# A change to a kernel

A Trainium2 kernel in raw Bass. Each change is traced through the code before it is run; then its result is given, and at the end why.

## The inputs

From the reference program:

~~~python
D_MODEL = 1024
BATCH = 1
SEQ = 512
DEPTH = 1
HEAD_DIM = 64
ATTN_HEADS = 8
ATTN_KV_HEADS = 2
ATTN_GROUP = ATTN_HEADS // ATTN_KV_HEADS
RET_HEADS = 8
ATTN_WIDTH = ATTN_HEADS * HEAD_DIM
KV_WIDTH = ATTN_KV_HEADS * HEAD_DIM
RET_WIDTH = RET_HEADS * HEAD_DIM
MIX_WIDTH = ATTN_WIDTH + RET_WIDTH
IN_PROJ = ATTN_WIDTH + 2 * KV_WIDTH + 4 * RET_WIDTH
WINDOW = 128
BLOCK = 128
RET_CHUNK = 128
ROPE_THETA = 10000.0
D_FF = -(-8 * D_MODEL // (3 * 256)) * 256
EPS = 1e-6
NEG_INF = -1e30
D_FF_2 = 2816
MLSTM_HEADS = 4
MLSTM_DQK = 128
MLSTM_DV = 256
MLSTM_CHUNK = 64
CONV_WIDTH = 4
FOX_HEADS = 16
FOX_DH = 64
FOX_BLOCK = 128
N_MOD = 9
MLSTM_QK = MLSTM_HEADS * MLSTM_DQK
MLSTM_V = MLSTM_HEADS * MLSTM_DV
FOX_W = FOX_HEADS * FOX_DH
MIX_SPLITS = (MLSTM_QK, MLSTM_QK, MLSTM_V, MLSTM_V, MLSTM_HEADS, MLSTM_HEADS, FOX_W, FOX_W, FOX_W, FOX_HEADS, D_MODEL, D_MODEL)
MIX_WIDTH_2 = 2 * MLSTM_QK + 2 * MLSTM_V + 2 * MLSTM_HEADS + 3 * FOX_W + FOX_HEADS + 2 * D_MODEL
def setup_inputs(seed=0):
    out = dict(first_inputs(seed))
    for name, value in second_inputs(seed + 1).items():
        if name != "x":
            out[name + "_2"] = value
    return out
def setup_inputs(seed=0):
    import zlib
    import numpy as np
    out = dict(_drawn_inputs(seed))
    spreads = {}
    factors = {'attn_norm_w': 2.814,
     'q_norm_w': 8.0,
     'k_norm_w': 8.0,
     'attn_sink': 8.0,
     'ret_norm_w': 6.735,
     'ffn_norm_w': 4.19,
     'b_ada_2': 4.579,
     'ffn1_norm_g_2': 8.0,
     'mix_norm_g_2': 8.0,
     'conv_b_2': 64.0,
     'mlstm_norm_g_2': 64.0,
     'fox_q_norm_g_2': 8.0,
     'fox_k_norm_g_2': 8.0,
     'ffn2_norm_g_2': 8.0,
     'conv_w_2': 8.0}
    for name, (base, spread) in spreads.items():
        noise = np.random.default_rng([zlib.crc32(name.encode()), seed]).standard_normal(out[name].shape)
        drawn = base * np.exp(spread * noise) if base else spread * noise
        out[name] = __import__('jax').numpy.asarray(drawn.astype(out[name].dtype))
    for name, factor in factors.items():
        out[name] = (out[name] * factor).astype(out[name].dtype)
    return out
~~~

## The kernel

This version passes the check below. Parts that the changes do not touch are left out, as marked.

~~~python
from contextlib import ExitStack
import numpy as np
import concourse.bass as bass
from concourse import mybir
F32 = mybir.dt.float32
F32R = mybir.dt.float32r
BF16 = mybir.dt.bfloat16
ALU = mybir.AluOpType
ACT = mybir.ActivationFunctionType
AX = mybir.AxisListType
P = 128
S = 512
# ... lines 13 to 17 left out
FC = FF // P
HALF = FC // 2
WC = KC * P
# ... lines 21 to 23 left out
AH = 8
# ... lines 25 to 35 left out
SLAB = {}
TILE = {}
_n = _q = 0
for _name, _count in (("att", N_ATT), ("ret", N_RET), ("out", N_OUT), ("ff0", N_FF), ("down0", N_DOWN),
                      ("ff1", N_FF), ("down1", N_DOWN), ("mlstm", N_MLSTM), ("fox", N_FOX),
                      ("merge", N_MERGE), ("out2", N_OUT), ("ff2", N_FF), ("down2", N_DOWN)):
    SLAB[_name], TILE[_name] = _n, _q
# ... lines 43 to 54 left out
PRIMED = ("act_lo", "ada_acc", "evac0", "evac1", "f_qk", "m_conv", "m_nMd", "m_qk", "m_turned", "m_values",
          "m_weighted", "m_gated", "m_y", "mg", "mg_lo", "norm_sum", "probs_scaled", "rope_out", "row_split", "ssum",
          "w_lo", "x_lo", "y_lo", "yb_lo", "z_lo")
def build(nc, x_in, cols_in, const_in, rel_in, w_in, wd_in, ada_in, c_in, gates_in, out):
    ctx = ExitStack()
    with ctx:
# ... lines 61 to 63 left out
        def sem(name):
            if name not in sems:
                sems[name] = ctx.enter_context(nc.semaphore(name))
            return sems[name]
# ... lines 68 to 70 left out
        xh = sb("xh", [P, KC, S], F32R)
        xl = sb("xl", [P, KC, S], F32R)
# ... lines 73 to 139 left out
        yah = sb("yah", [P, KC, S], F32R, mix)
        yal = sb("yal", [P, KC, S], F32R, mix)
# ... lines 142 to 177 left out
        fox = ExitStack()
        fraw = sb("fraw", [P, 2, S], F32, fox)
        fsq = sb("fsq", [P, 2, S], F32, fox)
        frs = sb("frs", [P, 2, S], F32, fox)
        fq = sb("fq", [P, 2, S], F32, fox)
        fk = sb("fk", [P, 2, S], F32, fox)
        fvraw = sb("fvraw", [P, S], F32, fox)
        fv = sb("fv", [P, NB, P], F32, fox)
        fprob = sb("fprob", [P, 2, S], F32, fox)
        fpT = sb("fpT", [P, 2, S], F32, fox)
        ybh = sb("ybh", [P, KC, S], F32R, fox)
        ybl = sb("ybl", [P, KC, S], F32R, fox)
        fox.close()
# ... lines 191 to 194 left out
        br = sb("br", [P, 2, S], F32, mix)
        mg = sb("mg", [P, 1, S], F32, mix)
        mix.close()
        bank = [ctx.enter_context(nc.psum_tensor(f"bank{i}", [P, S], F32)) for i in range(8)]
        proj = bank[0:2]
        def c1(name, i=0, rows=slice(0, P)):
            if isinstance(i, int):
                return col[rows, COL[name] + i:COL[name] + i + 1]
            return col[rows, bass.ds(i + COL[name], 1)]
# ... lines 204 to 210 stand in the diff
        def block_at(b):
            return slice(P, 3 * P) if b == 1 else slice(0, (b + 1) * P)
        RET_BESIDE = (((0, 0, 8),), ((1, 0, 6),), ((1, 6, 8), (2, 0, 4)), ((2, 4, 8),))
        QT = 1 + AH // 2
        def keys(b):
            return max(0, b - 1), min(NB - 1, b + 1)
        def halves(e):
            return slice(e * DH, e * DH + DH), slice(DH - e * DH, P - e * DH)
        def window(k):
            lo, hi = keys(k // 2)
            return (hi - lo + 1) * P
        SINK = 3 * P
        FIRST = {1: "ff0", 2: "ff1", 3: "mlstm", 4: "ff2"}
# ... lines 224 to 231 left out
        def _(sp):
            for name in PRIMED:
                sp.sem_inc(sem(name), 1)
            def load(n, s, src, width):
                if not isinstance(n, int) or n >= 2:
# ... lines 237 to 240 left out
            def load_wide(i, per, n0, k):
                n = n0 - downs_before(n0) + k
                src = w_in[n] if i is None else w_in[bass.ds(i * per + n, 1)].rearrange("a p n -> (a p) n")
                load(n0 + k if i is None else i * per + (n0 + k), (n0 + k) % 2, src, WC)
# ... lines 245 to 251 left out
            def down_loop(run, first=0):
                with sp.Fori(0, N_DOWN // 2 - first) as i:
                    for k in range(2):
                        load_down(run, i, 2 * first + k)
# ... lines 256 to 302 left out
            down_loop(1, first=1)
            wide_loop(SLAB["mlstm"], (SLAB["down2"] - SLAB["mlstm"]) // 2)
            down_loop(2)
            base = TILE["down2"] // 2
# ... lines 307 to 312 left out
        def _(pool):
# ... lines 314 to 319 left out
            def after_norm(r):
# ... lines 321 to 323 left out
                else:
                    pool.wait_ge(sem("w_lo"), primed(n + 5))
                    pool.wait_ge(sem("w_hi"), n + 6)
                    nc.gpsimd.tensor_tensor(wlo[:, 1, 0:WC], raw[:, 1, 0:WC], whi[:, 1, 0:WC].bitcast(F32),
                                            ALU.subtract).then_inc(sem("w_lo"), 1)
            pool.wait_ge(sem("w_lo"), primed(SLAB["out"] + 4))
            low_loop(SLAB["out"] + 4, SLAB["ff0"] - SLAB["out"] - 2, WC)
            after_norm(1)
            low_loop(SLAB["ff0"] + 6, N_FF - 6, WC)
            low_loop(SLAB["down0"], N_DOWN, DC)
            low_loop(SLAB["ff1"], 2, WC)
            after_norm(2)
            low_loop(SLAB["ff1"] + 6, N_FF - 6, WC)
            low_loop(SLAB["down1"], N_DOWN, DC)
            low_loop(SLAB["mlstm"], 2, WC)
            after_norm(3)
            low_loop(SLAB["mlstm"] + 6, SLAB["fox"] - SLAB["mlstm"] - 2, WC)
            pool.wait_ge(sem("w_lo"), primed(SLAB["merge"] + 2))
            low_loop(SLAB["merge"] + 2, SLAB["ff2"] - SLAB["merge"], WC)
            after_norm(4)
            low_loop(SLAB["ff2"] + 6, N_FF - 6, WC)
            low_loop(SLAB["down2"], N_DOWN, DC)
        @block.tensor
        def _(pe):
            def slab(n, s, b, uses, ih, il, chunks, first=True, last=True, ready=None, part=None):
                lo, hi = part or (0, len(chunks))
                if lo == 0:
                    pe.wait_ge(sem("w_lo"), primed(n + 1))
                if lo == 0 and first:
                    pe.wait_ge(sem(f"evac{b}"), primed(uses))
                for j in range(lo, hi):
                    k = chunks[j]
                    if ready:
                        pe.wait_ge(sem(ready[0]), primed(ready[1] + k + 1))
                    W = slice(j * P, j * P + P)
                    for a, (w, v) in enumerate(((whi, ih), (whi, il), (wlo, ih))):
                        mm = nc.tensor.matmul(proj[b][:], w[:, s, W], v[:, k, :], start=first and j == 0 and a == 0,
# ... lines 361 to 368 stand in the diff
                nc.tensor.matmul(bank[at][:], ones[:], ssum[:], start=True, stop=False, skip_group_check=True)
            def norm_sum_last(r, at=6):
                pe.wait_ge(sem("sq"), KC * (r + 1))
                nc.tensor.matmul(bank[at][:], ones[:], sqn[:, (KC - 1) % 2, :], start=False, stop=True,
                                 skip_group_check=True).then_inc(sem("norm_sum"), 1)
            def unscaled(r, hi, lo, dst, at, j, done, rows=P):
                for k in range(KC):
                    if j == 0:
                        pe.wait_ge(sem("z_lo"), primed(KC * r + k + 1))
                        if k == 2:
# ... lines 379 to 383 left out
                    if r > 1:
                        for a, w in enumerate((hi, lo)):
                            nc.tensor.matmul(bank[5][0:rows, at:at + 2], w(k), shs[:, r - 2, k, :], start=k == 0 and a == 0,
                                             stop=k == KC - 1 and a == 1, skip_group_check=True)
                    for a, (w, v) in enumerate(((hi, xh), (hi, xl), (lo, xh))):
# ... lines 389 to 397 left out
            def down(run):
                with pe.Fori(0, KC // 2) as i:
                    for s in range(2):
                        for f in range(2):
                            n = i * 4 + (SLAB[f"down{run}"] + 2 * s + f)
                            slab(n, f, s, i + (TILE[f"down{run}"] + s) // 2, acth, actl,
                                 range(f * HALF, f * HALF + HALF), first=f == 0, last=f == 1,
                                 ready=("act_lo", run * FC))
# ... lines 406 to 423 left out
            def win_scores(t, b, beside=lambda: None):
                lo, hi = keys(b)
# ... lines 426 to 432 left out
                C = slice(lo * P, (hi + 1) * P)
# ... lines 434 to 437 left out
                beside()
# ... lines 439 to 446 left out
            def win_turn(t, k):
# ... lines 448 to 450 left out
                elif isinstance(t, int) and t == 0:
                    pe.wait_ge(sem("rope_var"), QT)
                else:
                    pe.wait_ge(sem("rope_out"), primed(t * 2 + QT))
# ... lines 455 to 457 left out
            def win_values(t, b):
                lo, hi = keys(b)
# ... lines 460 to 465 left out
                for j in range(hi - lo + 1):
                    for e in range(2):
                        H = slice(e * DH, e * DH + DH)
                        mm = nc.tensor.matmul(bank[7][H, b * P:(b + 1) * P], vtok[:, lo + j, H], pT[:, e, j * P:(j + 1) * P],
                                              start=j == 0, stop=j == hi - lo, skip_group_check=True)
                mm.then_inc(sem("values"), 2)
            def ret_turn_keys(t):
                pe.wait_ge(sem("evac1"), primed(t * 2 + (TILE["ret"] // 2 + 1)))
                pe.wait_ge(sem("rope_out"), primed(t * 2 + QT))
                nc.tensor.matmul(bank[4][:], rot[:], rraw[:, 1, :], start=True, stop=True).then_inc(sem("rope_rot"), 1)
            def ret_keys_turn(t):
                pe.wait_ge(sem("rope_out"), primed(t * 2 + (QT + 2)))
# ... lines 478 to 513 left out
            def ret_sum(t):
                pe.wait_ge(sem("y_lo"), primed(t * 2 + 1))
                pe.wait_ge(sem("ret_sq"), t + 1)
                nc.tensor.matmul(bank[7][:], blk[:], rsq[:], start=True, stop=True).then_inc(sem("ret_ss"), 1)
            def mixing_step(t, more=True):
                for b in range(NB):
                    win_turn(t, 2 * b)
                    win_turn(t, 2 * b + 1)
                    if b == 0:
                        win_scores(t, 1)
                    elif b + 1 < NB:
                        win_scores(t, b + 1, beside=lambda: win_values(t, b - 1))
                    else:
                        win_values(t, NB - 2)
                    if b == 1:
# ... lines 529 to 536 stand in the diff
                            wide("ret", t, 4, j, part=(lo, hi))
                    if b == 2:
                        ret_turn_keys(t)
                win_values(t, NB - 1)
                ret_keys_turn(t)
                ret_scores()
                pe.wait_ge(sem("evac0"), primed(t * 2 + (TILE["ret"] // 2 + 2)))
                transpose_values(vraw, bank[4], "vT")
                wide("ret", t, 4, 3, part=(0, 5))
                ret_states(t)
                ret_inner(t)
                if more:
                    win_scores(t + 1, 0)
                wide("ret", t, 4, 3, part=(5, KC))
# ... lines 551 to 553 left out
            for p in range(N_ATT):
                if p == 0:
                    wide("att", 0, 2, 0, ready=("z_lo", 0))
                    continue
                if p == 2:
                    wide("att", 0, 2, p, part=(0, 2))
                    norm_sum(0, at=4)
                    norm_sum_last(0, at=4)
                    wide("att", 0, 2, p, part=(2, KC // 2))
                else:
                    wide("att", 0, 2, p, part=(0, KC // 2))
# ... lines 565 to 570 left out
                wide("att", 0, 2, p, part=(KC // 2, KC))
            wide("ret", 0, 4, 0, part=(0, 4))
# ... lines 573 to 576 left out
            mixing_step(AH // 2 - 1, more=False)
            for s, lo, hi in ((0, 0, 2), (0, 2, KC - 1), (1, 0, KC // 2), (0, KC - 1, KC), (1, KC // 2, KC)):
                if (s, lo) == (0, 2):
                    ret_sum(AH // 2 - 1)
                wide("out", 0, 2, s, ready=("y_lo", 0), ih=yh, il=yl, part=(lo, hi))
            with pe.Fori(0, N_OUT // 2 - 1) as i:
                for s in range(2):
                    wide("out", i, 2, s + 2, ih=yh, il=yl)
            def ff_slab(run, i, s):
                n = SLAB[f"ff{run}"] + s
                uses = (TILE[f"ff{run}"] + s) // 2 - (1 if s < 4 else 0)
                slab(i * 4 + n, s % 2, s % 2, i * 2 + uses, xh, xl, range(KC), ready=("x_lo", KC * (NORM[run] - 1)) if s == 2 else None)
# ... lines 589 to 610 left out
                for c in range(b, NB):
                    mm = nc.tensor.matmul(bank[4 + c][:, 0:DV + 1], sT[:, b % 2, (c - b) * P:(c - b + 1) * P], mv[:, b, :],
                                          start=b == 0, stop=b == c, skip_group_check=True)
                mm.then_inc(sem("m_values"), 1)
            def mlstm_turn_back(hd):
                pe.wait_ge(sem("m_scaled"), hd * NB + NB)
                for j in range(2):
                    for c in range(NB):
                        tr = nc.tensor.transpose(bank[2 + j][:, c * P:(c + 1) * P], hm[:, c, j * P:(j + 1) * P], ident[:])
                    tr.then_inc(sem("m_back"), 1)
# ... lines 621 to 627 stand in the diff
                    transpose_values(mvT[:, j, :], bank[2 + j], "m_turned")
                wide("mlstm", hd, 6, 5, part=(0, KC // 2))
                if first:
                    pe.wait_ge(sem("frow"), 1)
                    for b in range(NB):
                        tr = nc.tensor.transpose(bank[6][:, b * 96:(b + 1) * 96], mf[:, b * P:(b + 1) * P], ident[0:96, 0:96])
                    tr.then_inc(sem("m_cols"), 1)
                    pe.wait_ge(sem("sel_ready"), MH)
                    pe.wait_ge(sem("m_rows"), 3)
                nc.tensor.matmul(bank[4][:], head, msM[:], start=True, stop=True).then_inc(sem("m_bcast"), 1)
                wide("mlstm", hd, 6, 5, part=(KC // 2, KC))
# ... lines 639 to 642 left out
                if first:
# ... lines 644 to 649 left out
                wide("mlstm", hd, 6, 6)
                wide("mlstm", hd, 6, 7, part=(0, 6))
                mlstm_turn_back(hd)
                wide("mlstm", hd, 6, 7, part=(6, KC))
            slab(SLAB["mlstm"] + 1, 1, 1, (TILE["mlstm"] + 1) // 2, xh, xl, range(KC), ready=("x_lo", KC * 2))
            mlstm_head(0, first=True)
# ... lines 656 to 658 left out
            def fox_scores(t, tt, b, beside=lambda: None):
                W = (b + 1) * P
                C = block_at(b)
                pe.wait_ge(sem("probs"), t * 8 + (UA + (2 * b if b > 1 else 0)))
                if b == 0:
                    pe.wait_ge(sem("f_qk"), primed(t * 2 + 2))
                    pe.wait_ge(sem("f_sel"), t + 1)
                for e in range(2):
                    H = slice(e * DH, e * DH + DH)
                    nc.tensor.matmul(bank[2 + e][:, C], fq[H, tt, b * P:W], fk[H, tt, 0:W], start=True, stop=False,
                                     skip_group_check=True)
                for e in range(2):
                    H = slice(e * DH, e * DH + DH)
                    nc.tensor.matmul(bank[2 + e][:, C], selp[H, tt, :], fsp[H, 0:W], start=False, stop=False,
                                     skip_group_check=True)
                beside()
                for e in range(2):
                    nc.tensor.matmul(bank[2 + e][:, C.stop - P:C.stop], identb[:], leb[:], start=False, stop=True,
                                     skip_group_check=True).then_inc(sem("scores"), 1)
# ... lines 678 to 686 left out
            def fox_values(t, b):
                at = block_at(b).start
                pe.wait_ge(sem("pT_copied"), t * 8 + (UA + max(4, 2 * b + 2)))
                if b == 0:
                    pe.wait_ge(sem("f_v"), t + 1)
                    pe.wait_ge(sem("yb_lo"), primed(t))
                for j in range(b + 1):
                    for e in range(2):
                        H = slice(e * DH, e * DH + DH)
                        mm = nc.tensor.matmul(bank[7][H, b * P:(b + 1) * P], fv[:, j, H], fpT[:, e, at + j * P:at + (j + 1) * P],
                                              start=j == 0, stop=j == b, skip_group_check=True)
                mm.then_inc(sem("values"), 2)
            def fox_squares(i, s):
                for k in (s - 1, s):
                    pe.wait_ge(sem(f"evac{k % 2}"), primed(i * 3 + (TILE["fox"] + k) // 2 + 1))
# ... lines 702 to 706 left out
                                         skip_group_check=True).then_inc(sem("f_ss"), 1)
            def fox_turn_values(t, i, s):
                pe.wait_ge(sem(f"evac{s % 2}"), primed(i * 3 + (TILE["fox"] + s) // 2 + 1))
                transpose_values(fvraw, bank[4], "f_vT")
            def fox_pair(i, tt, more=True):
                t = i * 2 + tt
                s = 3 * tt + 4
                for b in range(1, NB):
                    for k in SHORT if b == 1 else (2 * b, 2 * b + 1):
                        fox_turn(t, k)
                    if b == 1:
# ... lines 718 to 726 stand in the diff
                        fox_values(t, 2)
# ... lines 728 to 737 stand in the diff
                            wide("merge", 0, 4, 1, ih=yah, il=yal, ready=("m_y", 0), part=(lo, hi))
                        else:
                            wide("merge", 0, 4, 2, part=(lo, hi))
                fox_values(t, NB - 1)
            wide("fox", 0, 6, 2, part=(0, 7))
            fox_squares(0, 1)
            fox_sums(1)
            wide("fox", 0, 6, 2, part=(7, KC))
            pe.wait_ge(sem("f_ln"), 1)
            wide("fox", 0, 6, 3, part=(0, 4))
            pe.wait_ge(sem("f_rows"), 4)
            pe.wait_ge(sem("m_gated"), primed(MH * 2))
# ... lines 750 to 755 stand in the diff
            fox_pair(FH // 4 - 1, 0)
            fox_pair(FH // 4 - 1, 1, more=False)
            wide("merge", 0, 4, 3, ih=ybh, il=ybl, ready=("yb_lo", 0))
            with pe.Fori(0, KC - 1) as m:
                wide("merge", m, 4, 4)
                wide("merge", m, 4, 5, ih=yah, il=yal)
                wide("merge", m, 4, 6)
                wide("merge", m, 4, 7, ih=ybh, il=ybl)
            with pe.Fori(0, N_OUT // 2) as i:
                for s in range(2):
                    wide("out2", i, 2, s, ih=mgh, il=mgl, ready=("mg_lo", 0))
# ... lines 767 to 769 left out
        def _(act):
            def split(i, per, n0, k, width):
                s = (n0 + k) % 2
                act.wait_ge(sem(f"raw_in{s}"), i * (8 * per) + ((n0 + k) // 2 * 16 + 16))
                if not isinstance(i, int) or i * per + n0 + k >= 2:
                    act.wait_ge(sem("mm_done"), i * per + (n0 + k - 1))
                nc.scalar.activation(whi[:, s, 0:width], raw[:, s, 0:width], ACT.Copy).then_inc(sem("w_hi"), 1)
            def width(name):
                return DC if name.startswith("down") else WC
            def steps(name, per, count, body, after=None, i0=0):
                def ahead_in(i, last):
                    def ahead(k):
                        if last and k >= per - 2:
                            if after:
                                split(0, 2, SLAB[after], k - (per - 2), width(after))
                        else:
                            split(i, per, SLAB[name] + i0 * per + 2, k, width(name))
# ... lines 787 to 800 left out
            def z_high(r, m, weight):
                nc.scalar.activation(chunk(xh, m), chunk(h, m), ACT.Identity, scale=weight(m)).then_inc(sem("z_hi"), 1)
            def norm(r, shift=None, splits={}):
                act.wait_ge(sem("norm_sum"), primed(r + 1))
                inverse_root("norm", r, bank[6][:], rstd[:], D)
                for c in range(KC):
                    if c in splits:
                        split(0, 2, SLAB[FIRST[r]] + 2, splits[c], WC)
# ... lines 809 to 811 left out
                    if shift is None:
                        nc.scalar.activation(xh[:, c, :], tmp[c % 3], ACT.Copy).then_inc(sem("x_hi"), 1)
                        continue
                    sh = modc[:, shift * KC + c:shift * KC + c + 1]
                    nc.scalar.activation(xh[:, c, :], tmp[c % 3], ACT.Identity, bias=sh).then_inc(sem("x_hi"), 1)
# ... lines 817 to 821 left out
            split(0, 2, 0, 0, WC)
# ... lines 823 to 826 left out
            split(0, 2, 0, 1, WC)
            def first_square(c):
                nc.scalar.activation(first_squares[c], chunk(h, c), ACT.Square).then_inc(sem("sq"), 1)
            def first_norm():
                act.wait_ge(sem("norm_sum"), primed(1))
                nc.scalar.activation(ssum[:], bank[4][:], ACT.Copy).then_inc(sem("sumx"), 1)
                inverse_root("norm", 0, bank[4][:], rstd[:], D)
            def rope_tile(p):
                matmuls(p + 1)
                act.wait_ge(sem("rope_out"), primed(max(p - 1, 0)))
                for e in range(2):
                    H, O = halves(e)
# ... lines 839 to 845 stand in the diff
                act.wait_ge(sem("rope_ln"), p + 1)
                nc.scalar.activation(rr[:], rr[:], ACT.Exp, scale=-0.5).then_inc(sem("rope_rstd"), 1)
            def win_exps(t, k):
                e = k % 2
                act.wait_ge(sem("negmax"), t * 8 + (k + 1))
                if k >= 2:
                    act.wait_ge(sem("pT_ready"), t * 8 + (k - 1))
                st = stat[:, e, :]
                W = window(k)
                nc.scalar.activation(prob[:, e, 0:W + 1], bank[2 + e][:, SINK - W:SINK + 1], ACT.Exp, bias=st[:, 1:2],
                                     accum_out=st[:, 2:3]).then_inc(sem("probs"), 1)
# ... lines 857 to 879 left out
            def mixing_step(t, more=True, tail=True):
                n = SLAB["ret"]
                for b in range(NB):
                    win_copy(t, 2 * b)
                    win_copy(t, 2 * b + 1)
                    if b + 1 < NB:
                        win_exps(t, 2 * b + 2)
                        win_exps(t, 2 * b + 3)
                    if b == 0 and tail:
                        ret_roots(t - 1)
                    if b == 1:
                        split(t, 4, n, 2, WC)
                    if b == 2:
                        split(t, 4, n, 3, WC)
# ... lines 894 to 896 left out
                split(t, 4, n, 4, WC)
                act.wait_ge(sem("vT"), t + 2)
                nc.scalar.activation(rvtok[:].rearrange("p b n -> p (b n)"), bank[4][:], ACT.Copy).then_inc(sem("vtok"), 1)
                if more:
                    win_exps(t + 1, 0)
                    win_exps(t + 1, 1)
                act.preload_act_table(ACT.Silu)
                act.wait_ge(sem("evac1"), primed(t * 2 + (TILE["ret"] // 2 + 2)))
# ... lines 905 to 907 left out
                split(t, 4, n, 5, WC)
                act.preload_act_table_set("natural_log_exp_and_others")
            act.wait_ge(sem("q_scale"), 1)
            for c in range(3):
                first_square(c)
            rope_tile(0)
            for c in range(3, KC):
                first_square(c)
            rope_tile(1)
# ... lines 917 to 924 stand in the diff
                    ret_key_decays()
# ... lines 926 to 935 stand in the diff
            mixing_step(0, tail=False)
            with act.Fori(0, AH // 2 - 2) as i:
                mixing_step(i + 1)
            mixing_step(AH // 2 - 1, more=False)
            ret_roots(AH // 2 - 1)
            def square_added(r, name, i, s, weight):
                act.wait_ge(sem(f"evac{s}"), primed(i + ((TILE[name] + s) // 2 + 1)))
                square_chunk(r, i * 2 + s, s)
                z_high(r, i * 2 + s, weight)
# ... lines 945 to 958 left out
            def ff_step(run, i0):
                def step(i, ahead):
                    for jj in range(2):
                        matmuls(i * 4 + (SLAB[f"ff{run}"] + 4 * i0 + 2 * jj + 1))
                        nc.scalar.activation(gsil[:, jj, :], proj[0][:], ACT.Silu).then_inc(sem("evac0"), 1)
# ... lines 964 to 966 left out
                        act.wait_ge(sem("evac1"), primed(i * 2 + (TILE[f"ff{run}"] // 2 + 2 * i0 + jj + 1)))
                        nc.scalar.activation(chunk(acth, j), aprod[:, jj, :], ACT.Copy).then_inc(sem("act_hi"), 1)
                return step
            def ff_first(run):
                n = SLAB[f"ff{run}"]
                split(0, 4, n + 2, 2, WC)
                act.wait_ge(sem("evac0"), primed(TILE[f"ff{run}"] // 2 + 1))
# ... lines 974 to 984 left out
                nc.scalar.activation(gsil[:, 1, :], proj[0][:], ACT.Silu).then_inc(sem("evac0"), 1)
                split(0, 4, n + 2, 3, WC)
                act.wait_ge(sem("evac1"), primed(TILE[f"ff{run}"] // 2 + 2))
# ... lines 988 to 994 left out
            def scale_of(r):
                if r == 1:
                    return lambda m: c1("ffn_norm", m)
                return lambda m: scl[:, bass.ds(m + (r - 2) * KC, 1)] if not isinstance(m, int) else scl[:, m + (r - 2) * KC:m + (r - 2) * KC + 1]
# ... lines 999 to 1005 left out
            steps("down1", 4, N_DOWN // 4, down_step(3, "down1", scale_of(3)), "mlstm")
# ... lines 1007 to 1011 left out
            def conv_tile(hd, j, i, s):
                matmuls(i * 6 + (SLAB["mlstm"] + s + 1))
# ... lines 1014 to 1016 left out
                split(i, 6, SLAB["mlstm"], s + 2, WC)
# ... lines 1018 to 1023 left out
            def mlstm_head(hd, more=True, first=False):
                n = SLAB["mlstm"]
                for j in range(2):
# ... lines 1027 to 1030 left out
                    split(hd, 6, n, j + 4, WC)
                if first:
# ... lines 1033 to 1046 left out
                if not first:
                    split(hd, 6, n, 6, WC)
# ... lines 1049 to 1052 left out
                if first:
# ... lines 1054 to 1062 left out
                if first:
                    split(hd, 6, n, 6, WC)
# ... lines 1065 to 1071 left out
                split(hd, 6, n, 7, WC)
# ... lines 1073 to 1075 left out
                act.wait_ge(sem("evac1"), primed(hd * 3 + (TILE["mlstm"] // 2 + 3)))
# ... lines 1077 to 1087 left out
                if more:
# ... lines 1089 to 1091 left out
                if more:
# ... lines 1093 to 1095 left out
                for j in range(2):
                    act.wait_ge(sem("m_gated"), primed(hd * 2 + (j + 1)))
                    nc.scalar.activation(chunk(yah, hd * 2 + j), hn[:, j, :], ACT.Copy).then_inc(sem("m_yhi"), 1)
            def fox_tile(p, i, s, j, later=False):
                matmuls(i * 6 + (SLAB["fox"] + s + 1))
# ... lines 1101 to 1109 left out
                if not later:
                    split(i, 6, SLAB["fox"], s + 2, WC)
# ... lines 1112 to 1117 left out
            mlstm_head(0, first=True)
            with act.Fori(0, MH - 2) as i:
                mlstm_head(i + 1)
            mlstm_head(MH - 1, more=False)
# ... lines 1122 to 1138 left out
            def fox_values(i, s):
                matmuls(i * 6 + (SLAB["fox"] + s + 1))
                nc.scalar.activation(fvraw[:], proj[s % 2][:], ACT.Identity,
                                     bias=c1("b_fox", i * 6 + s)).then_inc(sem(f"evac{s % 2}"), 1)
            def fox_log(p, s, j):
                act.wait_ge(sem("f_ss"), p * 4 + 4)
                nc.scalar.activation(frs[:, j, :], (bank[4], proj[s % 2])[j][:], ACT.Ln, scale=1.0 / DH,
                                     bias=epsc[:]).then_inc(sem("f_ln"), 1)
            def fox_root(p, j):
                act.wait_ge(sem("f_ln"), p * 2 + (2 - j))
                nc.scalar.activation(frs[:, j, :], frs[:, j, :], ACT.Exp, scale=-0.5).then_inc(sem("f_rstd"), 1)
            def merge_tile(j):
                matmuls(SLAB["merge"] + j + 1)
# ... lines 1152 to 1156 left out
                split(0, 4, SLAB["merge"], j + 2, WC)
            def fox_pair(i, tt, more=True):
                t = i * 2 + tt
                s = 3 * tt + 4
# ... lines 1161 to 1164 left out
                if more:
# ... lines 1166 to 1170 left out
                if more:
                    split(i, 6, SLAB["fox"], s + 1, WC)
# ... lines 1173 to 1178 left out
                if more:
                    fox_log(t + 1, s, 1)
                fox_exps(t, 7)
                if more:
# ... lines 1183 to 1185 left out
                    split(i, 6, SLAB["fox"], s + 3, WC)
                    fox_values(i, s + 1)
                for k in (6, 7):
                    fox_copy(t, k)
                if more:
# ... lines 1191 to 1200 left out
            fox_values(0, 2)
            split(0, 6, SLAB["fox"], 4, WC)
            for k in SHORT:
                fox_exps(0, k)
            with act.Fori(0, FH // 4 - 1) as i:
                for tt in range(2):
                    fox_pair(i, tt)
            fox_pair(FH // 4 - 1, 0)
            fox_pair(FH // 4 - 1, 1, more=False)
# ... lines 1210 to 1212 left out
            def merge_step(i, ahead):
                n = SLAB["merge"] + 4
                for j in range(2):
                    matmuls(i * 4 + (n + 2 * j + 1))
                    act.wait_ge(sem("evac1"), primed(i * 2 + (TILE["merge"] // 2 + j + 1)))
# ... lines 1218 to 1223 left out
            act.wait_ge(sem("evac0"), primed(TILE["merge"] // 2 + 2))
            for j in range(2):
                nc.scalar.activation(sg[:, j, :], sg[:, j, :], ACT.Sigmoid).then_inc(sem("mg_sig"), 1)
            matmuls(SLAB["merge"] + 4)
            split(0, 4, SLAB["merge"], 5, WC)
            merge_high(0)
            steps("merge", 4, KC - 1, merge_step, "out2", i0=1)
# ... lines 1231 to 1236 left out
        def _(dve):
# ... lines 1238 to 1240 left out
            def weight_low(i, per, n0, k):
                n = n0 + k
                dve.wait_ge(sem("w_lo"), primed(i * per + n))
                dve.wait_ge(sem("w_hi"), i * per + (n + 1))
                V.tensor_tensor(wlo[:, n % 2, 0:WC], raw[:, n % 2, 0:WC], whi[:, n % 2, 0:WC].bitcast(F32),
                                ALU.subtract).then_inc(sem("w_lo"), 1)
# ... lines 1247 to 1254 left out
            def z_low(r, m, weight):
                dve.wait_ge(sem("z_hi"), m + (KC * r + 1))
                V.scalar_tensor_tensor(chunk(xl, m), chunk(h, m), weight(m), chunk(xh, m).bitcast(F32), ALU.mult,
                                       ALU.subtract).then_inc(sem("z_lo"), 1)
            def norm(r, weight, shift=None, beside=None):
# ... lines 1260 to 1264 left out
                def low(c):
                    dve.wait_ge(sem("x_hi"), KC * (r - 1) + c + 1)
                    sh = 0.0 if shift is None else modc[:, shift * KC + c:shift * KC + c + 1]
                    V.scalar_tensor_tensor(xl[:, c, :], tmp[c % 3], sh, xh[:, c, :].bitcast(F32), ALU.add,
                                           ALU.subtract).then_inc(sem("x_lo"), 1)
                first = SLAB[FIRST[r]] + 2
# ... lines 1271 to 1273 left out
                for c in range(KC):
                    low(c)
                    if c == 0 and r != 3:
                        weight_low(0, 2, first, 0)
                    if c + 3 < KC:
                        scaled(c + 3)
                weight_low(0, 2, first, 0 if r == 3 else 1)
                if r == 3:
                    beside()
# ... lines 1283 to 1302 left out
            weight_low(0, 2, 0, 0)
# ... lines 1304 to 1307 left out
            V.tensor_tensor(wlo[:, 1, 0:WC], raw[:, 1, 0:WC], whi[:, 1, 0:WC].bitcast(F32), ALU.subtract).then_inc(sem("w_lo"), 1)
            dve.wait_ge(sem("sq"), 2)
            V.tensor_tensor(ssum[:], first_squares[0], first_squares[1], ALU.add).then_inc(sem("ssum"), 2)
            for c in range(2, KC - 1):
                if c == 3:
                    weight_low(0, 2, 0, 2)
# ... lines 1314 to 1325 left out
            def rope_part(p, slot, turned, part, turns):
                if part == 0:
                    dve.wait_ge(sem("rope_rot"), turns)
                    dve.wait_ge(sem("rope_out"), primed(p))
                    V.tensor_tensor(rt[:, 0, :], bank[turned][:], sin[:], ALU.mult).then_inc(sem("rope_part"), 1)
                else:
                    V.tensor_tensor(rt[:, 1, :], rraw[:, slot, :], cos[:], ALU.mult).then_inc(sem("rope_part"), 1)
            def rope_var(p):
                dve.wait_ge(sem("rope_ss"), p * 2 + 2)
                dve.wait_ge(sem("sumx"), 1)
                V.scalar_tensor_tensor(rr[:], ssum[:], DH * EPS / D, bank[5 + p % 2 * 2][:], ALU.mult,
                                       ALU.add).then_inc(sem("rope_var"), 1)
            def normed_rope(p, dst):
                if p == 0:
# ... lines 1340 to 1347 stand in the diff
                    win_scale(0, 1)
                    local_values()
                dve.wait_ge(sem("rope_part"), p * 2 + 2)
                V.tensor_tensor(rt[:, 0, :], rt[:, 0, :], rt[:, 1, :], ALU.add).then_inc(sem("rope_sum"), 1)
                dve.wait_ge(sem("rope_sum"), p + 1)
                dve.wait_ge(sem("rope_rstd"), p + 1)
                V.tensor_tensor(dst, rt[:, 0, :], rr[:], ALU.mult).then_inc(sem("rope_out"), 1)
            def ret_turn_queries(t):
                dve.wait_ge(sem("rope_out"), primed(t * 2 + QT))
                dve.wait_ge(sem("evac0"), primed(t * 2 + (TILE["ret"] // 2 + 1)))
# ... lines 1358 to 1360 left out
            def ret_rope_queries(t):
                V.tensor_tensor(rt[:, 1, :], rraw[:, 0, :], cos[:], ALU.mult).then_inc(sem("rope_part"), 1)
                dve.wait_ge(sem("rope_part"), t * 7 + (2 * QT + 5))
                V.tensor_tensor(rqf[:], rt[:, 1, :], rt[:, 0, :], ALU.subtract).then_inc(sem("rope_out"), 1)
            def ret_rope_keys(t, part):
                if part < 2:
                    rope_part(t * 2 + (QT + 1), 1, 4, part, t + (2 * QT + 1))
                else:
                    dve.wait_ge(sem("rope_part"), t * 7 + (2 * QT + 7))
# ... lines 1370 to 1377 left out
            def ret_queries(t):
                dve.wait_ge(sem("rope_out"), primed(t * 2 + (QT + 1)))
# ... lines 1380 to 1408 left out
            def maxima(u, k, width, at=0):
                st = stat[:, k % 2, :]
                dve.wait_ge(sem("scores"), u + (k + 1))
                if not isinstance(u, int) or u + k > 0:
# ... lines 1413 to 1416 left out
            def win_maxima(t, k):
                dve.wait_ge(sem("sink"), t * 2 + 2)
                maxima(t * 8, k, window(k) + 1, at=SINK - window(k))
# ... lines 1420 to 1451 left out
            def mixing_step(t, more=True, tail=True):
                n = SLAB["ret"]
                for b in range(NB):
# ... lines 1455 to 1457 left out
                    if b == 1:
# ... lines 1459 to 1461 left out
                        weight_low(t, 4, n, 1)
                    if b == 2:
                        weight_low(t, 4, n, 2)
# ... lines 1465 to 1467 left out
                    if b + 1 < NB:
                        win_maxima(t, 2 * b + 2)
                        win_maxima(t, 2 * b + 3)
# ... lines 1471 to 1477 left out
                for part in range(3):
                    ret_rope_keys(t, part)
                weight_low(t, 4, n, 3)
# ... lines 1481 to 1485 left out
                if more:
                    dve.wait_ge(sem("ret_decayed"), t * 2 + 2)
                    sinks(t + 1)
                dve.wait_ge(sem("y_hi"), t + 1)
                V.tensor_tensor(chunk(yl, t * 2), bank[7][:], chunk(yh, t * 2).bitcast(F32), ALU.subtract).then_inc(sem("y_lo"), 1)
                ret_queries(t)
                weight_low(t, 4, n, 4)
                ret_scans(t)
                if more:
                    win_maxima(t + 1, 0)
                    win_maxima(t + 1, 1)
                    win_scale(t + 1, 0)
# ... lines 1498 to 1508 stand in the diff
            dve.wait_ge(sem("rel_in"), 16)
            dve.wait_ge(sem("ret_consts"), 12)
            mixing_step(0, tail=False)
            with dve.Fori(0, AH // 2 - 2) as i:
                mixing_step(i + 1)
            mixing_step(AH // 2 - 1, more=False)
            weight_low(0, 2, SLAB["out"], 1)
            ret_gated(AH // 2 - 1)
            ret_out(AH // 2 - 1)
            def scale_of(r):
                if r == 1:
                    return lambda m: c1("ffn_norm", m)
                return lambda m: scl[:, bass.ds(m + (r - 2) * KC, 1)] if not isinstance(m, int) else scl[:, m + (r - 2) * KC:m + (r - 2) * KC + 1]
            def add_tile(name, per, r, gate, i, s, last=False, low=False):
                m = i * 2 + s
                matmuls(i * (2 * per) + (SLAB[name] + per * (s + 1)))
                V.scalar_tensor_tensor(chunk(h, m), proj[s][:], gate(m), chunk(h, m), ALU.mult,
                                       ALU.add).then_inc(sem(f"evac{s}"), 1)
                if low:
                    weight_low(0, 2, SLAB[name], 2 + s)
# ... lines 1529 to 1534 left out
            def add_tiles(name, per, r, gate, first=0):
                if r is not None:
                    clear_sum(r)
                for i in range(first):
                    for s in range(2):
                        add_tile(name, per, r, gate, i, s, low=True)
                with dve.Fori(0, KC // 2 - 1 - first) as i:
                    for s in range(2):
                        add_tile(name, per, r, gate, i + first, s)
                add_tile(name, per, r, gate, KC // 2 - 1, 0)
                add_tile(name, per, r, gate, KC // 2 - 1, 1, last=True)
            def ff_product(run, i, i0, jj):
                j = i * 2 + (2 * i0 + jj)
                matmuls(i * 4 + (SLAB[f"ff{run}"] + 4 * i0 + 2 * jj + 2))
                dve.wait_ge(sem("evac0"), primed(i * 2 + (TILE[f"ff{run}"] // 2 + 2 * i0 + jj + 1)))
# ... lines 1550 to 1553 left out
            def ff_first(run):
                n = SLAB[f"ff{run}"]
                matmuls(n + 1)
                V.tensor_tensor(aprod[:, 1, :], bank[2][:], rstd[:], ALU.mult).then_inc(sem("evac0"), 1)
# ... lines 1558 to 1564 left out
                weight_low(0, 2, n, 4)
                dve.wait_ge(sem("evac1"), primed(TILE[f"ff{run}"] // 2 + 1))
# ... lines 1567 to 1608 left out
            add_tiles("out", 1, 1, lambda m: 1.0, first=1)
# ... lines 1610 to 1658 left out
            def convolve(hd, j):
                dve.wait_ge(sem(f"evac{j}"), primed(hd * 3 + (TILE["mlstm"] // 2 + 1)))
# ... lines 1661 to 1668 left out
            norm(3, lambda c: scl[:, KC + c:KC + c + 1], shift=3, beside=gates_scaled)
            V.tensor_tensor(qz[:, 0, CONV - 1:], bank[2][:], rstd[:], ALU.mult).then_inc(sem("evac0"), 1)
            shift_column(0, 3)
            dve.wait_ge(sem("z_bias"), 4)
            dve.wait_ge(sem("evac0"), primed(TILE["mlstm"] // 2 + 1))
# ... lines 1674 to 1679 left out
            weight_low(0, 2, SLAB["mlstm"], 3)
# ... lines 1681 to 1688 left out
            weight_low(0, 2, SLAB["mlstm"], 4)
# ... lines 1690 to 1701 left out
            weight_low(0, 2, SLAB["mlstm"], 5)
            def mlstm_head(hd, more=True):
# ... lines 1704 to 1730 left out
                if more:
                    convolve(hd + 1, 0)
                dve.wait_ge(sem("m_sig"), hd * 2 + 2)
                dve.wait_ge(sem("m_y"), primed(hd * 2))
# ... lines 1735 to 1738 left out
                if more:
                    convolve(hd + 1, 1)
                for j in range(2):
                    dve.wait_ge(sem("m_yhi"), hd * 2 + (j + 1))
                    V.tensor_tensor(chunk(yal, hd * 2 + j), hn[:, j, :], chunk(yah, hd * 2 + j).bitcast(F32),
                                    ALU.subtract).then_inc(sem("m_y"), 1)
# ... lines 1745 to 1753 left out
            mlstm_head(MH - 1, more=False)
# ... lines 1755 to 1776 left out
            def fox_pair(i, tt, more=True):
                t = i * 2 + tt
                s = SLAB["fox"] + 3 * tt + 4
# ... lines 1780 to 1783 left out
                if more:
                    weight_low(i, 6, s, 1)
                    fox_selector(t + 1, 1 - tt)
                for k in (6, 7):
                    fox_maxima(t, k)
                if more:
                    weight_low(i, 6, s, 2)
                for k in (6, 7):
                    fox_scale(t, k)
                if more:
                    for j in (1, 0):
                        fox_normed(t + 1, 1 - tt, j)
                    weight_low(i, 6, s, 3)
# ... lines 1797 to 1808 left out
            weight_low(0, 6, SLAB["fox"], 4)
            for k in SHORT:
                fox_scale(0, k)
            with dve.Fori(0, FH // 4 - 1) as i:
                for tt in range(2):
                    fox_pair(i, tt)
            fox_pair(FH // 4 - 1, 0)
            fox_pair(FH // 4 - 1, 1, more=False)
            def branch(m, j):
                matmuls(m * 4 + (SLAB["merge"] + 2 * j + 2))
                dve.wait_ge(sem("mg"), primed(m))
                dve.wait_ge(sem("evac0"), primed(m * 2 + (TILE["merge"] // 2 + j + 1)))
                V.tensor_tensor(br[:, j, :], proj[1][:], sg[:, j, :], ALU.mult).then_inc(sem("evac1"), 1)
            def merged(m):
                dve.wait_ge(sem("evac1"), primed(m * 2 + (TILE["merge"] // 2 + 2)))
# ... lines 1824 to 1827 left out
            dve.wait_ge(sem("evac1"), primed(TILE["merge"] // 2 + 1))
# ... lines 1829 to 1866 left out
def kernel(**inputs):
# ... lines 1868 to 1893 left out
    merge = [t for m in range(KC) for t in (gates[m], wa[m], gates[KC + m], wb[m])]
    f1, f2 = a["ffn1_w_in_2"][0], a["ffn2_w_in_2"][0]
    w_all = np.stack(att + ret + out1 + pairs(a["w_gate"][0], a["w_up"][0]) + pairs(f1[:, :FF], f1[:, FF:])
                     + [tile(w_mix, slice(c, c + P)) for c in m_at + f_at] + merge + tiles(a["w_out_2"][0])
# ... lines 1898 to 1935 left out
~~~

## The check

Each version is built for the chip and then run in the instruction-level simulator with its race detector on. The run must end, and the outputs must be finite and agree with the reference within bounds. A version can fail by a data race, a semaphore race, a deadlock, NaN or inf, wrong values, a read of memory that it has not written, or a refusal by the build. The simulator fills memory that was never written with NaN and refuses most reads of bytes that still belong to an earlier tile.

## Change 1, to the kernel above

~~~diff
--- before.py
+++ after.py
@@ -204,7 +204,8 @@
         def chunk(t, m):
             flat = t[:].rearrange("p c s -> p (c s)") if len(t.shape) == 3 else t
             return flat[:, m * S:m * S + S] if isinstance(m, int) else flat[:, bass.ds(m * S, S)]
-        LAST_BESIDE = {1: ((1, 0, 7),), 2: ((1, 7, 8), (2, 0, 5)), 3: ((2, 5, 8),)}
+        BESIDE = {1: ((0, 4, 8), (1, 0, 4)), 2: ((1, 4, 8), (2, 0, 4)), 3: ((2, 4, 8), (3, 0, 4))}
+        LAST_BESIDE = {1: ((1, 2, 8),), 2: ((2, 0, 5),), 3: ((2, 5, 8),)}
         SHORT = (0, 2, 1, 3)
         def place(k):
             return k if k > 3 else SHORT.index(k)
@@ -361,8 +362,8 @@
                                               stop=last and j == len(chunks) - 1 and a == 2, skip_group_check=True)
                 if hi == len(chunks):
                     mm.then_inc(sem("mm_done"), 1)
-            def wide(name, i, per, s, ready=None, ih=xh, il=xl, part=None):
-                slab(i * per + (SLAB[name] + s), s % 2, s % 2, i * (per // 2) + (TILE[name] + s) // 2, ih, il,
+            def wide(name, i, per, s, ready=None, ih=xh, il=xl, part=None, early=0):
+                slab(i * per + (SLAB[name] + s), s % 2, s % 2, i * (per // 2) + (TILE[name] + s) // 2 - early, ih, il,
                      range(KC), ready=ready, part=part)
             def norm_sum(r, at=6):
                 pe.wait_ge(sem("ssum"), primed((KC - 1) * (r + 1)))
@@ -529,8 +530,8 @@
                         wide("ret", t, 4, 1, part=(0, 6))
                     elif b == 0:
                         if t > 0:
+                            ret_sum(t - 1)
                             wide("ret", t, 4, 0, part=(0, 4))
-                            ret_sum(t - 1)
                         wide("ret", t, 4, 0, part=(4, KC))
                     else:
                         for j, lo, hi in RET_BESIDE[b]:
@@ -621,7 +622,7 @@
             def mlstm_head(hd, first=False):
                 head = sel[:, bass.ds(hd, 1), :].rearrange("p a n -> p (a n)")
                 for s in range(2, 5):
-                    wide("mlstm", hd, 6, s)
+                    wide("mlstm", hd, 6, s, early=first and s == 2)
                 for j in range(2):
                     pe.wait_ge(sem(f"evac{j}"), primed(hd * 3 + (TILE["mlstm"] // 2 + 2)))
                     pe.wait_ge(sem("m_gated"), primed(hd * 2))
@@ -718,9 +719,7 @@
                         fox_turn_values(t, i, s - 2)
                         fox_scores(t, tt, 2)
                     elif b == 2:
-                        if more:
-                            fox_squares(i, s)
-                        fox_scores(t, tt, 3, beside=lambda: (fox_values(t, 0), fox_values(t, 1)))
+                        fox_scores(t, tt, 3, beside=lambda: (fox_values(t, 0), fox_squares(i, s) if more else None, fox_values(t, 1)))
                         if more:
                             fox_sums(s)
                     else:
@@ -728,10 +727,14 @@
                         if more:
                             fox_scores(t + 1, 1 - tt, 0)
                             fox_scores(t + 1, 1 - tt, 1)
+                    for j, lo, hi in BESIDE[b] if more else ():
+                        if (j, lo) == (2, 0):
+                            pe.wait_ge(sem("f_ln"), t * 2 + 3)
+                        if j < 3 or not isinstance(i, int):
+                            wide("fox", i, 6, s + j, part=(lo, hi))
+                        else:
+                            wide("merge", 0, 4, 1, ih=yah, il=yal, ready=("m_y", 0), part=(0, 2))
                     if more:
-                        if b == 3:
-                            pe.wait_ge(sem("f_ln"), t * 2 + 3)
-                        wide("fox", i, 6, s + b - 1)
                         continue
                     for j, lo, hi in LAST_BESIDE[b]:
                         if j == 1:
@@ -750,6 +753,7 @@
             fox_scores(0, 0, 0)
             fox_scores(0, 0, 1)
             wide("fox", 0, 6, 3, part=(4, KC))
+            wide("fox", 0, 6, 4, part=(0, 4))
             with pe.Fori(0, FH // 4 - 1) as i:
                 for tt in range(2):
                     fox_pair(i, tt)
@@ -839,7 +843,8 @@
                     nc.scalar.activation(rsq[O, :], proj[p % 2][H, :], ACT.Square)
                 nc.scalar.activation(rraw[:, p % 2, :], proj[p % 2][:], ACT.Identity,
                                      scale=c1("q_norm" if p else "k_norm")).then_inc(sem(f"evac{p % 2}"), 1)
-                split(0, 2, 0, p + 2, WC)
+                if p < 2:
+                    split(0, 2, 0, p + 2, WC)
             def rope_roots(p):
                 act.wait_ge(sem("rope_var"), p + 1)
                 nc.scalar.activation(rr[:], rr[:], ACT.Ln, scale=1.0 / DH, bias=eps2[:]).then_inc(sem("rope_ln"), 1)
@@ -917,8 +922,14 @@
             first_norm()
             rope_roots(0)
             for p in range(1, QT):
-                if p > 1:
-                    rope_tile(p)
+                if p + 1 < QT:
+                    rope_tile(p + 1)
+                if p == QT - 1:
+                    win_exps(0, 0)
+                    win_exps(0, 1)
+                rope_roots(p)
+                if p + 1 < QT:
+                    split(0, 2, 0, p + 3, WC)
                 if p == 2:
                     act.wait_ge(sem("rel_in"), 16)
                     act.wait_ge(sem("lgp"), 2)
@@ -926,10 +937,6 @@
                     ret_query_decays(0)
                 if p > 1:
                     ret_query_decays(p - 1)
-                if p == QT - 1:
-                    win_exps(0, 0)
-                    win_exps(0, 1)
-                rope_roots(p)
             split(0, 2, 0, N_ATT + 1, WC)
             act.wait_ge(sem("vT"), 1)
             nc.scalar.activation(vtok[:].rearrange("p b n -> p (b n)"), bank[4][:], ACT.Copy).then_inc(sem("vtok"), 1)
@@ -1340,8 +1347,11 @@
                     dve.wait_ge(sem("angles_in"), 64)
                 for part in range(2):
                     rope_part(p, p % 2, 6, part, p * 2 + 2)
-                if p == 0:
-                    weight_low(0, 2, 0, 3)
+                if p == QT - 1:
+                    win_maxima(0, 0)
+                    win_maxima(0, 1)
+                if p != 1:
+                    weight_low(0, 2, 0, p + 2 if p else 3)
                 rope_var(p)
                 if p == QT - 1:
                     win_scale(0, 0)
@@ -1498,11 +1508,6 @@
                     win_scale(t + 1, 1)
                 ret_tile(t, 3)
             for p in range(QT):
-                if p > 1:
-                    weight_low(0, 2, 0, p + 2)
-                if p == QT - 1:
-                    win_maxima(0, 0)
-                    win_maxima(0, 1)
                 normed_rope(p, qall[:, p - 1, :] if p else kf[:])
                 if p == 1:
                     const_casts()
~~~

### Trace

1. Inventory, in diff order.
- New `BESIDE` table and a shorter `LAST_BESIDE` change the slab interleaving in the PE `fox_pair`.
- `wide` gains `early`, subtracted from the evac count.
- `ret_sum(t - 1)` (bank 7) moves ahead of ret slab 0 chunks 0..3.
- mlstm slab 2 of the first head waits for one evac0 fewer.
- `fox_squares` moves into the `beside` of `fox_scores(t, tt, 3)`.
- Fox slabs are cut into parts, with the `f_ln` wait at slab j=2. The prologue issues slab 4 chunks 0..3.
- ACT: `rope_tile` splits only for p<2. The loop runs tile p+1, then roots p, then split p+3, and the decays come later.
- DVE: `weight_low(p+2)` and `win_maxima(0, 0/1)` move inside `normed_rope`, after the two rope parts.

2. Are the fox parts complete? For tt=0, s=4, the prologue issues slab 4 (0,4). Then b=1 issues slab 4 (4,8) and slab 5 (0,4), b=2 issues slab 5 (4,8) and slab 6 (0,4), and b=3 issues slab 6 (4,8) and slab 7 (0,4). For tt=1, s=7 starts at slab 7 (4,8) and ends with slab 10 (0,4), which is slab 4 of i+1. A middle trip, i=1, gives slabs 10..13 and 13..16 the same way. For i=3, tt=0 the slabs are 22, 23 and 24, and 24 is merge slab 0, as the old `s + b - 1` reached too. j=3 with an integer i takes merge slab 1 (0,2), and the last pair does `(1, 2, 8)`. Each chunk occurs once, and the `w_lo` and evac waits run where lo==0.

3. Can PE block in a fox cycle? Slab s+1 at b=1 needs `weight_low(i, 6, s, 1)`. ACT's `split(..., s + 1)` needs only slab s-1. Slab s+2 at b=2 needs ACT's split s+2, hence slab s, which is finished at b=1. Its DVE low half follows `fox_maxima` 6 and 7, whose scores PE has issued already. Slab s+3 at b=3 needs `split(i, 6, SLAB["fox"], s + 3)`, hence slab s+1, finished at b=2. ACT's `fox_values(i, s + 1)` supplies the evac of that bank, before copies 6 and 7. DVE's `weight_low(i, 6, s, 3)` follows `fox_normed(t + 1)`, on which `fox_scores(t + 1, ...)` at b=3 waited already. No cycle appears in the printed lines. Lines 1173-1178 and 1191-1200 are left out.

4. Is the bank of slab s+2 free? `fox_log` reads `proj[s % 2]` for j=1. Log 1 of pair t+1 raises `f_ln` to 2(t+1)+1 = 2t+3, and PE now waits for exactly that before `(2, 0)`. For t=0 the value is 3, for t=6 it is 15. Slab s+2 also waits for the evac of slab s.

5. Does moving `fox_squares` stall scores 6 and 7? It waits for evac of s-1 and s. The old order waited for them even before the scores opened, so ACT produces both without scores 6 or 7. `fox_values(t, 0)` in front needs `f_v` and the SHORT copies, neither of which needs the squares. When more is false the lambda yields None and never calls it. `fox_sums` stays behind the scores and writes `proj[s % 2]` and bank 4 while slab s+1 is half open on the other proj bank. The prologue does the same with slab 2 at (0,7).

6. `fvraw`: ACT overwrites it after slab s+1. PE read it in `fox_turn_values` at b=1, before slab s+1's parts. The Trainium skill's TensorE page states that matmuls complete in program order, so `mm_done` of s+1 covers that read.

7. ACT rope order, QT=5. Splits: tiles 0 and 1 give 2 and 3, the loop gives 4, 5, 6, then 7. Each occurs once and in order. p=1: tile 2 needs slab 2, whose weights are ready; roots 1 needs `rope_var` 2; then split 4. DVE p=2 does `weight_low` 4 before `rope_var(2)`. ACT's tile 3 needs slab 3, whose low half came at p=0, so roots 2 can follow. DVE p=3 takes slab 5 after split 5, and p=4 takes slab 6 after split 6. The low halves are 3 (p=0), 4, 5, 6, with p=1 skipped, which matches the former set.

8. Is `rraw` overwritten early? Tile p+1 waits for `rope_out` primed(p), so DVE finished item p-1, the last user of slot (p+1)%2. That also covers `rope_var(p-1)` reading bank 5 or 7.

9. Bank 6: rotation p+1 could now come before DVE has read rotation p, since tile p+1 no longer follows roots p. Old tile 1 already preceded roots 0, so the guard for rotation 1 had to come from PE's own left-out lines. Whether that guard holds for every p cannot be read.

10. DVE p=4: `win_maxima(0, 0)` now precedes `weight_low` 6. Ret slab 0 on PE waits for that low half. If `win_scores(0, 0)` stood after `wide("ret", 0, 4, 0, part=(0, 4))`, the two would wait for each other. The call is in lines 565-570 or 573-576, left out. No cycle can be shown. ACT's `win_exps` before roots 4 only needs `negmax`, issued before `rope_var(4)`.

11. `ret_sum(t - 1)` earlier: it needs `y_lo` and `ret_sq` of the previous tile, products of `ret_inner(t - 1)`. The final tail calls it after just two chunks of an out slab, so a full slab is no precondition. Bank 7 is next written by `win_values`, later on PE.

12. `early` on mlstm slab 2: evac0 must reach primed(TILE/2) instead of one more. Slab 0 of this stage lies in bank 2, per `V.tensor_tensor(qz[:, 0, CONV - 1:], bank[2][:], rstd[:], ALU.mult).then_inc(sem("evac0"), 1)`. Therefore `proj[0]` was last read by the down1 add, which the reduced count covers. `first and s == 2` is a Python bool, and subtracting it is legal; for later heads it is False.

13. Can slab 2's evacuation increment evac0 before DVE's qz increment? DVE's wait for primed(TILE/2 + 1) would then be satisfiable by another engine. DVE makes slab 2's low half before the qz product, so PE may finish early. What orders ACT is in lines 1112-1117 and 1027-1030, left out. Head 0 needs its convolved queries passed through ACT, and ff's twin has `act.wait_ge(sem("evac0"), ...)`. This stays the weakest place, without a visible fault.

14. Weighing: the slab parts, counts and proj bank reuse close on printed waits. Three questions rest on unseen lines: the evac0 increment order, the place of `win_scores(0, 0)`, and the bank 6 guard. The riskiest new access is slab s+2 writing `proj[s % 2]` at b=2, closed by `pe.wait_ge(sem("f_ln"), t * 2 + 3)`. The forecast is a pass, with a semaphore race on evac0 or a hang as the main alternatives.

Verdict before the run: it passes the check (chance of passing: 71 in 100).

### Result

The version passed the check.

## Why change 1 passed

A near version failed with a data race:

~~~text
PsumBankConflict: PSUM bank conflict (core 0): PE WRITE(bank0) and the earlier Activation READ(bank0) both use PSUM bank 0, partitions 0-31, and nothing orders them: the earlier instruction is Activation instruction #645 and engine PE is only synchronized with Activation instructions through #641.
Prior Instruction I-6657 : ACT Activation wait:S[f_ss]>=R[Activation_tmp_6654] out=[dt.float32@frs_set+512:[[1024, 128], [1, 512]]] in=[dt.float32@bank0_set:[[512, 128], [1, 512]], dt.float32@epsc_set:[[1, 128], [1, 1]], 0.015625, 0] func=ActivationFunctionType.Ln  update:S[f_ln]++1
[cut]
~~~

From that version to this one:

~~~diff
--- before.py
+++ after.py
@@ -729,5 +729,5 @@
                             fox_scores(t + 1, 1 - tt, 1)
                     for j, lo, hi in BESIDE[b] if more else ():
-                        if (j, lo) == (2, 4):
+                        if (j, lo) == (2, 0):
                             pe.wait_ge(sem("f_ln"), t * 2 + 3)
                         if j < 3 or not isinstance(i, int):
~~~

Bank sharing decides this case. `fox_log` with j=1 reads `proj[s % 2]`, the bank that fox slab s+2 writes, since s and s+2 have the same parity. Slab s+2's own `evac` wait covers only the evacuation of slab s, not the later `Ln` read of the sums placed there.

The change splits slab s+2: chunks 0..3 come at b=2, through `(2, 0, 4)`, and chunks 4..7 at b=3. The first write is therefore at `(2, 0)`. The line under `if (j, lo) == (2, 0):`, `pe.wait_ge(sem("f_ln"), t * 2 + 3)`, stands before it. `fox_root` waits for `p * 2 + (2 - j)`, so log 1 of p = t+1 gives the count 2(t+1)+1 = 2t+3. Log 1 needs `f_ss`, and `fox_sums(s)` is issued before these parts, so the earlier wait closes no cycle there.

The near version waited at `(2, 4)`, after four chunks had been written. Its message names a PE write of bank0 against an Activation `Ln` that waits on `f_ss`, writes `frs_set+512` (j=1) and updates `f_ln`: exactly that read. The kernel before the change waited at b == 3, just ahead of the whole slab.

The same-bank rule is a skill page's as well: two engines on one bank and quadrant at once raise `PSUM_COLLISION`. The near version on a chip: not run.

The trace in hindsight. The forecast was right. Step 4 decided it: it found the `Ln` reader of `proj[s % 2]`, derived 2t+3 (3 at t=0, 15 at t=6) and placed the wait before the first write. Step 11 is false in one point: the `y_lo` count that `ret_sum` waits for is not a product of `ret_inner`. DVE raises it after `V.tensor_tensor(chunk(yl, t * 2), bank[7][:], ...)`, which reads the result of `win_values` in bank 7, the bank that `ret_sum` then overwrites. The wait still precedes the moved `ret_sum`, so the conclusion of that step holds. Steps 3, 9, 10 and 13 lean partly on left-out lines: the rest of ACT's fox order, the bank 6 guard, the place of `win_scores(0, 0)`, and what orders ACT's evac0 increment. The pass settles for the simulator that no hang, bank 6 race or evac0 semaphore race arises; it shows nothing about a chip, which was not run.

To carry over. When a matmul group is split so that its first part issues earlier, find every reader of that PSUM bank, including readers of other values parked there after the evacuation, and check that each wait stands before the first part, not before a later one.
